# A change to a kernel

A Trainium2 kernel in raw Bass. Each change is traced through the code before it is run; then its result is given, and at the end why.

## The inputs

From the reference program:

~~~python
D_MODEL = 1024
BATCH = 1
SEQ = 512
DEPTH = 1
HEAD_DIM = 64
FOX_HEADS = 8
NSA_HEADS = 8
NSA_KV_GROUPS = 2
NSA_REP = NSA_HEADS // NSA_KV_GROUPS
CMP_BLOCK = 32
CMP_STRIDE = 16
CMP_HIDDEN = 256
SLC_BLOCK = 64
SLC_TOPK = 16
WINDOW = 512
Q_BLOCK = 128
REL_BUCKETS = 32
REL_MAX_DIST = 128
D_FF = 4 * D_MODEL
RMS_EPS = 1e-6
NEG_INF = -1e30
FORCED_SCORE = 1e4
SCALE = HEAD_DIM ** -0.5
FOX_W = FOX_HEADS * HEAD_DIM
NSA_W = NSA_HEADS * HEAD_DIM
KV_W = NSA_KV_GROUPS * HEAD_DIM
IN_SPLITS = (FOX_W, FOX_W, FOX_W, FOX_HEADS,
             NSA_W, KV_W, KV_W, KV_W, KV_W, KV_W, KV_W, 3 * NSA_HEADS,
             D_MODEL, D_MODEL)
IN_WIDTH = sum(IN_SPLITS)
GRID_W = 64
CTX_LEN = 256
N_HEADS = 8
N_KV_HEADS = 2
HEAD_DIM_2 = 128
ROPE_THETA = 10000.0
CONV_DIM = 512
CONV_WIDTH = 31
FFN_DIM = 2816
FFN_CONV_WIDTH = 3
EPS = 1e-6
Q_DIM = N_HEADS * HEAD_DIM_2
KV_DIM = N_KV_HEADS * HEAD_DIM_2
IN_DIM = Q_DIM + 2 * KV_DIM + 2 * CONV_DIM + 2 * D_MODEL
def setup_inputs(seed=0):
    out = dict(first_inputs(seed))
    for name, value in second_inputs(seed + 1).items():
        if name != "x":
            out[name + "_2"] = value
    return out
def setup_inputs(seed=0):
    import zlib
    import numpy as np
    out = dict(_drawn_inputs(seed))
    spreads = {}
    factors = {'g_attn': 3.253,
     'cmp_pe_k': 6.225,
     'ctx_2': 8.0,
     'c_ctx_2': 3.549,
     'b_mod_2': 2.823,
     'norm1_g_2': 8.0,
     'q_norm_g_2': 8.0,
     'k_norm_g_2': 8.0,
     'conv_dw_b_2': 22.118,
     'conv_ln_g_2': 34.257,
     'conv_ln_b_2': 33.24,
     'norm2_g_2': 8.0,
     'ffn_dw_b_2': 23.131,
     'final_g_2': 9.161}
    for name, (base, spread) in spreads.items():
        noise = np.random.default_rng([zlib.crc32(name.encode()), seed]).standard_normal(out[name].shape)
        drawn = base * np.exp(spread * noise) if base else spread * noise
        out[name] = __import__('jax').numpy.asarray(drawn.astype(out[name].dtype))
    for name, factor in factors.items():
        out[name] = (out[name] * factor).astype(out[name].dtype)
    return out
~~~

## The kernel

This version passes the check below. Parts that the changes do not touch are left out, as marked.

~~~python
from contextlib import ExitStack
import numpy as np
import concourse.bass as bass
from concourse import mybir
F32 = mybir.dt.float32
F32R = mybir.dt.float32r
ALU = mybir.AluOpType
ACT = mybir.ActivationFunctionType
AX = mybir.AxisListType.X
P = 128
T = 512
D = 1024
KT = D // P
NT = T // P
FOX_PAIRS = 4
# ... lines 16 to 19 left out
CW = 32
FF = 4 * D
CTX = 256
H2, KV2 = 8, 2
# ... lines 24 to 33 left out
RING = 4
AHEAD = 2
REL_W = 639
C_ID, C_ONE, C_ROW, C_EPS, C_MASK, C_FOLD, C_COS, C_SIN = 0, 128, 256, 257, 264, 392, 456, 968
# ... lines 38 to 50 left out
GROUPS += [("kv2", 4), ("glu", 8), ("q2", 8), ("gate2", 16), ("attn_out", 8), ("conv_out", 4), ("out2", 8)]
HID = [8, 8, 6]
for _c in range(3):
    GROUPS += [(f"up_{_c}", 2 * HID[_c]), (f"down_{_c}", 8)]
PROJ = ["kc", "vc", "q0", "q1", "q2", "q3", "k0", "k1", "k2", "k3", "low", "c0", "v0", "v1", "c1", "v2", "v3", "c2",
# ... lines 56 to 66 left out
BASE, PANELS = {}, 0
for _n, _w in GROUPS:
    BASE[_n] = PANELS
    PANELS += _w
COUNT = dict(GROUPS)
def build(nc, a, out):
# ... lines 73 to 76 left out
    def place(name, shape, dt, at=None):
        n = int(np.prod(shape[1:]))
        n = (n + 7) // 8 * 8
        if at is None:
            at = mark["at"]
            mark["at"] += n
        assert at + n <= room, (name, at, n, room)
        return nc.alloc_sbuf_tensor_at(name, list(shape), dt, offset=base0 + 4 * at)
    raw = place("raw", [P, RING, 8, P], F32)
    w_hi = place("w_hi", [P, RING, 8, P], F32R)
    w_lo = place("w_lo", [P, RING, 8, P], F32R, 0)
# ... lines 88 to 90 left out
    X = place("X", [P, KT, T], F32)
# ... lines 92 to 96 left out
    sq_acc = place("sq_acc", [P, T], F32)
# ... lines 98 to 116 left out
    cmp_at = pool + 16896
    pt_hi = place("pt_hi", [P, 1280], F32R, cmp_at)
    pt_lo = place("pt_lo", [P, 1280], F32R, cmp_at + 1280)
    bias = place("bias", [P, 2, T], F32, spare)
    hsum = place("hsum", [P, 2, 256], F32, spare + 1024)
    sb = [place(f"sb{n}", [P, 1280], F32, at)
          for n, at in enumerate((rstd_at, rstd_at + 1280, cmp_at + 3584))]
    nqs = place("nqs", [P, 8, T], F32R, x_at)
    HALF = [slice(0, 64), slice(64, 128)]
    CMP_ROWS = [slice(0, CW), slice(CW, 2 * CW)]
    o_hi_of = [t[:].rearrange("p (k h) n -> p k h n", h=2)[:, :, 0, :] for t in (qs, nqs)]
    o_lo_of = [t[:].rearrange("p (k h) n -> p k h n", h=2)[:, :, 1, :] for t in (qs, nqs)]
    kd = [place(f"kd{n}", [P, 2, T], F32R, at) for n, at in enumerate((cst_at + C_COS, cmp_at + 2560))]
    blk_f = place("blk_f", [P, 16, 64], F32, cmp_at)
    blk = [place(f"blk{j}", [P, 16, 2, 64], F32R, cmp_at + 1024 + 2048 * j) for j in range(2)]
# ... lines 132 to 136 left out
    nq_v = place("nq_v", [P, T], F32, cmp_at)
    w2k = place("w2k", [P, 2, P], F32, tmp_at + 1024)
    w2v = place("w2v", [P, 2, 64], F32, tmp_at + 1280)
    lf_a = place("lf_a", [8, T], F32, rstd_at)
# ... lines 141 to 143 left out
    r_mask = place("r_mask", [8, 640], F32, spare + 2816)
    rs1 = place("rs1", [P, T], F32, tmp_at + 1536)
    sm = {"at": small_at}
    def sml(name, shape, dt=F32):
        t = place(name, shape, dt, sm["at"])
# ... lines 149 to 155 stand in the diff
            return vs[:, :, 2 * j:2 * j + 2, part, :]
        return vns[:, j - 4, :, :, part, :]
    kc_hi = sml("kc_hi", [P, 2, CW], F32R)
    kc_lo = sml("kc_lo", [P, 2, CW], F32R)
    gate_t = sml("gate_t", [P, NT, 24])
    row_max = sml("row_max", [P, 3, 4])
    neg_max = sml("neg_max", [P, 3, 4])
# ... lines 163 to 165 left out
    p_cmp = [sml("p_cmp0", [P, NT, CW]), sml("p_cmp1", [P, NT, CW]), place("p_cmp2", [P, NT, CW], F32, cmp_at + 5376)]
    hid_c = place("hid_c", [P, 2, 64], F32, cmp_at + 5504)
# ... lines 168 to 186 left out
    q2_hi = place("q2_hi", [P, H2, T], F32R, pool)
    q2_lo = place("q2_lo", [P, H2, T], F32R, pool + 4096)
# ... lines 189 to 208 left out
    q_r = place("q_r", [P, H2, NT], F32, spare + 3600)
# ... lines 210 to 230 left out
    ps = nc.alloc_psum_tensor("ps", [P, 8, T], F32)
    scratch_c = nc.dram_tensor("scratch_c", (8, T), F32).ap()
    scratch_x = nc.dram_tensor("scratch_x", (P, KT, T), F32).ap()
    scratch_f = nc.dram_tensor("scratch_f", (H2, P, NT), F32).ap()
# ... lines 235 to 238 left out
    def sem(name):
        if name not in sems:
            sems[name] = nc.alloc_semaphore(name)
        return sems[name]
    landed = [sem(f"panel_landed_{s}") for s in range(RING)]
    hi_ready = sem("panel_hi_ready")
    lo_ready = sem("panel_lo_ready")
    used = sem("panel_used")
    bank_free = sem("bank_free")
# ... lines 248 to 257 left out
    chain_v, chain_s = sem("vector_step"), sem("scalar_step")
# ... lines 259 to 304 left out
        bank, at = ((1, 3 * P), (2, 0), (1, 0), (0, 0))[t]
# ... lines 306 to 343 left out
    UNITS, PAIRS = 2 * H2, KEYS2 // (2 * P)
    CONV_BANK = (2, 0, 2, 6)
    def s2(e):
        return ps[:, 0:3, :].rearrange("p b n -> p (b n)")[:, KEYS2 * e:KEYS2 * (e + 1)]
# ... lines 348 to 412 left out
    def _(gp):
# ... lines 414 to 516 left out
        for m in range(8):
            gp.wait_ge(bank_free, BASE["attn_out"] + m + 1 + 2)
            gp.dma_start(X[:, m, :], scratch_x[:, m, :]).then_inc(sem("x_moved"), 16)
    @block.scalar
    def _(act):
        step = {"n": 0}
        def split_hi(i, u, group):
# ... lines 524 to 526 left out
            act.activation(w_hi[:, slot], raw[:, slot], ACT.Copy).then_inc(hi_ready, 1)
        def chain(ins):
            ins.then_inc(chain_s, 1)
            step["n"] += 1
            act.wait_ge(chain_s, step["n"])
# ... lines 532 to 576 left out
        def panel_hi(n, b=KT):
            act.wait_ge(landed[n % RING], 16 * (n // RING + 1))
            act.wait_ge(used, n + 1)
            act.activation(w_hi[:, n % RING, 0:b, :], raw[:, n % RING, 0:b, :], ACT.Copy).then_inc(hi_ready, 1)
# ... lines 581 to 587 left out
        def first_hi(m):
            act.wait_ge(landed[m], 16)
            act.activation(w_hi[:, m], raw[:, m], ACT.Copy).then_inc(hi_ready, 1)
# ... lines 591 to 597 left out
        for f in range(KT):
            act.wait_ge(in_x[X_PART_OF[f]], 16 if f else 32)
            act.activation(h_hi[:, f, :], X[:, f, :], ACT.Copy, scale=vcol("g_attn", f)).then_inc(n_hi, 1)
            if f in (0, 2):
                act.wait_ge(sem(f"first_slices_{f}"), 16)
                act.activation(w_hi[:, 0:2, f:f + 2, :], raw[:, 0:2, f:f + 2, :], ACT.Copy).then_inc(sem("first_high"), 1)
            if f == 4:
                for n in range(2):
                    act.wait_ge(landed[n], 16)
                    act.activation(w_hi[:, n, 4:8, :], raw[:, n, 4:8, :], ACT.Copy).then_inc(sem("first_high"), 1)
# ... lines 608 to 656 left out
        def hi_turn(s, j):
# ... lines 658 to 664 left out
            act.activation(pt_hi[0:rows, at:at + w], ps[0:rows, 4 + r % 2, 0:w], ACT.Copy).then_inc(sem("pt_hi_done"), 1)
# ... lines 666 to 680 left out
        for n, name in enumerate(PROJ[2:], 2):
# ... lines 682 to 699 left out
            if name == "c0":
                act.wait_ge(sem("forget_z"), 1)
                chain(act.activation(lf_a[:], zf[:], ACT.Abs))
                chain(act.activation(lf_a[:], lf_a[:], ACT.Exp, scale=-1.0))
                act.activation(lf_a[:], lf_a[:], ACT.Ln, bias=cst[0:8, C_ONE:C_ONE + 1]).then_inc(sem("low_columns"), 1)
# ... lines 705 to 928 left out
        def q2_hi_part(m):
            act.wait_ge(sem("q_val"), 2 * m + 2)
            act.activation(q2_hi[:, m, :], tmp_v[:, m % 2, :], ACT.Copy).then_inc(sem("q_hi_done"), 1)
        panel_hi(BASE["q2"] + AHEAD)
        for m in range(H2):
            q2_out(m)
            if m + 1 < H2:
# ... lines 936 to 938 left out
        act.wait_ge(sem("q_aux"), H2)
        act.activation(q_r[:], ps[:, 7, 0:H2 * NT].rearrange("p (h t) -> p h t", t=NT), ACT.Sqrt, bias=eps128)\
# ... lines 941 to 948 left out
        def gate2_sigmoid(g):
            act.wait_ge(bank_free, BASE["gate2"] + g + 1 + 2)
            act.activation(z2[g], z2[g], ACT.Sigmoid).then_inc(sem("gate_sig"), 1)
        def exp2(w, e):
            if w >= UNITS:
# ... lines 954 to 960 stand in the diff
                           accum_out=row_sum[:, h % 2, t:t + 1]).then_inc(sem("exp2_done"), 1)
        def hi_turn2(w, j):
            if 0 <= w < UNITS:
                r = PAIRS * w + j
                act.wait_ge(sem("turned2"), r + 1)
# ... lines 966 to 968 left out
        def o2_hi(h):
            act.wait_ge(sem("o_normed"), h + 1)
            act.activation(q2_hi[:, h, :], o_n[:], ACT.Copy).then_inc(sem("o2_hi_done"), 1)
        for w in range(UNITS + 2):
# ... lines 973 to 976 left out
            if w == UNITS:
                gate2_sigmoid(0)
            if w >= UNITS - 2:
# ... lines 980 to 987 left out
            if w == UNITS:
# ... lines 989 to 992 left out
        for m in range(8):
            i, u = divmod(m, RING)
            split_hi(i, u, "attn_out")
# ... lines 996 to 1002 left out
            if m == 3:
                act.wait_ge(sem("ln_column"), 2)
                act.activation(rstd[:], ps[:, 4, :], ACT.Sqrt, scale=1.0 / (CONV_T * P), bias=eps).then_inc(sem("ln_rms"), 1)
            if m in (4, 5):
                for f in (2 * m - 8, 2 * m - 7):
                    act.wait_ge(sem("ln_scaled"), f + 1)
                    act.wait_ge(sem("yc_lo_done"), f - 1) if f > 1 else None
                    chain(act.activation(tmp_s[:, f % 2, :], tmp_v[:, f % 2, :], ACT.Silu, scale=vcol("ln_g", f),
# ... lines 1011 to 1085 left out
    def _(dve):
        step = {"n": 0}
        def chain(ins):
            ins.then_inc(chain_v, 1)
            step["n"] += 1
            dve.wait_ge(chain_v, step["n"])
        def split_lo(i, u, group):
            slot = (u + AHEAD) % RING
            dve.wait_ge(hi_ready, i * RING + (BASE[group] + u + AHEAD + 1))
            dve.tensor_tensor(w_lo[:, slot], raw[:, slot], w_hi[:, slot].bitcast(F32), ALU.subtract).then_inc(lo_ready, 1)
        def low_panel():
            n, low = AT["low"], slice(32, 64)
            dve.wait_ge(hi_ready, n + 1)
            dve.tensor_tensor(w_hi[:, n % RING, :, low], raw[:, n % RING, :, low], w_hi[:, n % RING, :, low].bitcast(F32),
                              ALU.subtract).then_inc(lo_ready, 1)
# ... lines 1101 to 1107 left out
        def panel_lo(n, also=0, b=KT):
            dve.wait_ge(hi_ready, n + 1)
            dve.tensor_tensor(w_lo[:, n % RING, 0:b, :], raw[:, n % RING, 0:b, :], w_hi[:, n % RING, 0:b, :].bitcast(F32),
                              ALU.subtract)\
               .then_inc(lo_ready, 1 + also)
        dve.sem_inc(used, RING)
# ... lines 1114 to 1119 stand in the diff
            dve.wait_ge(n_hi, f + 1)
            dve.scalar_tensor_tensor(h_lo[:, f, :], X[:, f, :], vcol("g_attn", f), h_hi[:, f, :].bitcast(F32),
                                     ALU.mult, ALU.subtract).then_inc(n_lo, 1)
            if f in (0, 2):
                two = (slice(0, P), slice(0, 2), slice(f, f + 2))
                dve.wait_ge(sem("first_high"), f // 2 + 1)
                dve.tensor_tensor(w_lo[two], raw[two], w_hi[two].bitcast(F32), ALU.subtract).then_inc(sem("first_low"), 1)
            if f == 4:
                for n in range(2):
                    dve.wait_ge(sem("first_high"), n + 3)
                    dve.tensor_tensor(w_lo[:, n, 4:8, :], raw[:, n, 4:8, :], w_hi[:, n, 4:8, :].bitcast(F32), ALU.subtract)\
                       .then_inc(sem("first_low"), 1)
        dve.sem_inc(lo_ready, 2)
        for f in range(KT):
            dve.wait_ge(n_sq, f + 1)
            if f == 0:
                dve.tensor_copy(sq_acc[:], tmp_v[:, 0, :]).then_inc(n_acc, 1)
            else:
                dve.wait_ge(n_acc, f)
                dve.tensor_tensor(sq_acc[:], sq_acc[:], tmp_v[:, f % 2, :], ALU.add).then_inc(n_acc, 1)
# ... lines 1140 to 1144 left out
        chain(dve.reciprocal(rs1[:], rs1[:]))
        def blk_raw(kv, part):
# ... lines 1147 to 1154 left out
            dst = blk_f[64 * par:64 * par + 64, :, CW * g:CW * g + NCB]
            dve.tensor_tensor(dst, src, rms, ALU.mult).then_inc(sem("blk_raw"), 1)
        def blk_place(kv):
            pe = vec[:, V_AT["pe_v" if kv else "pe_k"]:V_AT["pe_v" if kv else "pe_k"] + 16]
            dve.wait_ge(sem("blk_raw"), 4 * kv + 4)
            for g in range(2):
                dst = blk_f[:, :, CW * g:CW * g + NCB]
# ... lines 1162 to 1192 left out
        for n, name in enumerate(PROJ[2:NONE], 2):
# ... lines 1194 to 1199 left out
            if name == "s0":
                dve.wait_ge(sem("rows_turned"), 1)
                chain(dve.tensor_copy(gate_t[:], ps[:, 7, 0:P].rearrange("p (t h) -> p t h", h=32)[:, :, 8:32]))
                dve.tensor_scalar(gate_t[:, 0, 0:24:3], gate_t[:, 0, 0:24:3], cst[:, C_ROW:C_ROW + 1], None, ALU.mult)\
                   .then_inc(sem("gate_t_ready"), 1)
            if name == "low":
                dve.wait_ge(used, done(n))
                dve.tensor_tensor(low_v[:], ps[0:32, BANK[name], :], rs1[0:32, :], ALU.mult)
                chain(dve.tensor_tensor(low_l[:], ps[32:64, BANK[name], :], rs1[32:64, :], ALU.mult))
                dve.tensor_tensor(low_v[:], low_v[:], low_l[:], ALU.add).then_inc(sem("proj_val"), 1)
                dve.wait_ge(sem("proj_val"), ORDER["low"] + 1)
                dve.tensor_scalar(zf[:], low_v[0:8, :], bf[:, 0:1], None, ALU.add).then_inc(sem("forget_z"), 1)
# ... lines 1212 to 1214 left out
                BETWEEN[name]()
            if name in SPLITS and name != "n3":
                proj_low(name)
            if name == "v1":
                dve.wait_ge(sem("forget_z"), 1)
# ... lines 1220 to 1226 stand in the diff
            if name == "q2":
                dve.wait_ge(in_small, 64)
                dve.wait_ge(sem("rel_out"), 1)
                dve.scalar_tensor_tensor(r8[:, 0:T], ps[0:8, 5, :], S8, r_mask[:, 0:T], ALU.mult, ALU.add)\
                   .then_inc(sem("rel_rows"), 1)
                dve.scalar_tensor_tensor(r8[:, T:640], ps[0:8, 6, 0:P], S8, r_mask[:, T:640], ALU.mult, ALU.add)\
                   .then_inc(sem("rel_rows"), 1)
            if name == "n1":
                dve.wait_ge(sem("compressed_hi"), 1)
                dve.tensor_tensor(kc_lo[:], ps[:, 6, P:P + 2 * CW].rearrange("p (g c) -> p g c", g=2), kc_hi[:].bitcast(F32),
# ... lines 1237 to 1245 left out
        def score(s, t):
# ... lines 1247 to 1260 left out
            dve.tensor_tensor_reduce(out=buf, in0=score_ps(s, t, w), in1=add, scale=-1.0 / S8, scalar=3e38,
                                     op0=ALU.add, op1=ALU.min, accum_out=neg_max[:, s % 3, t:t + 1])\
               .then_inc(sem("scored"), 1)
        def normalize_factor(s):
# ... lines 1265 to 1269 left out
            chain(dve.reciprocal(f, row_sum[:, s % 3, :]))
            if b is not None:
                head = p + NSA_PAIRS * half
                f2 = factor2[:, s % 3, :]
                chain(dve.tensor_tensor(f2, f, gate_t[:, :, 3 * head + b], ALU.mult))
                f = f2
            if kind == "cmp":
                p = p_cmp[big_of[s]]
                dve.tensor_tensor(p[:], p[:], f.unsqueeze(2).to_broadcast([P, NT, CW]), ALU.mult).then_inc(sem("normed"), 1)
# ... lines 1279 to 1287 left out
        def lo_turn(s, j):
# ... lines 1289 to 1293 left out
            low = pt_hi[CMP_ROWS[1], at:at + w] if inst[s][0] == "cmp" else pt_lo[:, at:at + w]
            dve.tensor_tensor(low, ps[0:rows, 4 + r % 2, 0:w],
                              pt_hi[0:rows, at:at + w].bitcast(F32), ALU.subtract).then_inc(sem("pt_lo_done"), 1)
        def o_lo(s):
# ... lines 1298 to 1301 left out
            hi, lo = o_hi_of[p // FOX_PAIRS], o_lo_of[p // FOX_PAIRS]
# ... lines 1303 to 1305 left out
            dve.tensor_tensor(lo[r, p % 4, :], o_sum[r, :], hi[r, p % 4, :].bitcast(F32), ALU.subtract)\
# ... lines 1307 to 1321 left out
        def gate_at(s, *slots):
            for n in slots:
                if (s, n) in GATE_ENDS:
                    gate_out(GATE_ENDS[s, n])
        def beside_first(s):
# ... lines 1327 to 1329 left out
            else:
                dve.wait_ge(sem("compressed_hi"), 2)
                for r in CMP_ROWS:
                    ins = dve.tensor_tensor(vcs[r, :, 1, :], ps[0:CW, 7, P:2 * P].rearrange("p (g d) -> p g d", g=2),
                                            vcs[0:CW, :, 0, :].bitcast(F32), ALU.subtract)
                ins.then_inc(sem("compressed_lo"), 1)
        def gate_low(s):
            for g in gates_ended(s) if s < NI + 2 else []:
                panel_lo(BASE["gate"] + g + AHEAD)
        def fox_step(s):
            score(s, 0)
# ... lines 1341 to 1351 stand in the diff
            normalize_tiles(s - 1, (2,))
            lo_turn(s - 2, 2)
            lo_turn(s - 2, 3)
            normalize_tiles(s - 1, (3,))
            gate_at(s, 3)
            o_lo(s - 3)
            score(s, 3)
            gate_at(s, 4)
            gate_low(s)
        def cmp_step(s):
# ... lines 1362 to 1364 left out
            gate_at(s, 0)
            score(s, 0)
            score(s, 1)
            gate_at(s, 1)
# ... lines 1369 to 1372 left out
            gate_at(s, 2)
# ... lines 1374 to 1377 left out
            gate_at(s, 3)
            gate_low(s)
        def slc_step(s):
            score(s, 0)
            lo_turn(s - 2, 0)
            gate_at(s, 0)
# ... lines 1384 to 1386 left out
            gate_at(s, 1)
            normalize_factor(s - 1)
            gate_at(s, 2)
            score(s, 2)
            gate_at(s, 3)
# ... lines 1392 to 1398 left out
        def win_step(s):
            gate_at(s, 0)
# ... lines 1401 to 1404 left out
            gate_at(s, 1)
# ... lines 1406 to 1408 left out
            gate_at(s, 2)
# ... lines 1410 to 1419 left out
            gate_at(s, 3)
# ... lines 1421 to 1442 left out
        for m in range(8):
# ... lines 1444 to 1448 left out
            chain(dve.tensor_tensor(tmp_s[:, 1, :], ps[:, b + 1, :], gate_z[m + 8][:], ALU.mult))
# ... lines 1450 to 1453 left out
        def add_squares(group, name, also=None):
            k = NORMS[name]
            def total_of(f):
                dve.wait_ge(n_sq, 8 * k + f + 1)
                if f == 0:
                    dve.tensor_copy(sq_acc[:], tmp_s[:, 0, :]).then_inc(n_acc, 1)
                else:
                    dve.wait_ge(n_acc, 8 * k + f)
                    dve.tensor_tensor(sq_acc[:], sq_acc[:], tmp_s[:, f % 2, :], ALU.add).then_inc(n_acc, 1)
# ... lines 1463 to 1470 left out
        def square_sum(name, at, c):
            dve.wait_ge(n_sq, SQ_BASE[name] + at + 1)
            if at == 0:
                dve.tensor_copy(sq_acc[:, c], tmp_s[:, 0, c]).then_inc(n_acc, 1)
            else:
                dve.wait_ge(n_acc, SQ_BASE[name] + at)
                dve.tensor_tensor(sq_acc[:, c], sq_acc[:, c], tmp_s[:, at % 2, c], ALU.add).then_inc(n_acc, 1)
# ... lines 1478 to 1589 left out
        def both_sums(f):
            k = NORMS["norm2"]
            dve.wait_ge(n_sq, 8 * k + f + 1)
            if f == 0:
                dve.tensor_copy(sq_acc[:], tmp_s[:, 0, :]).then_inc(n_acc, 1)
                dve.wait_ge(sem("plain_square"), 1)
                dve.tensor_copy(rstd[:], tmp_v[:, 0, :]).then_inc(sem("plain_sum"), 1)
            else:
                dve.wait_ge(n_acc, 8 * k + f)
                dve.tensor_tensor(sq_acc[:], sq_acc[:], tmp_s[:, f % 2, :], ALU.add).then_inc(n_acc, 1)
# ... lines 1600 to 1627 left out
        def diagonal(name, dst):
            dve.wait_ge(n_rms, SUMS[name] + 1)
            chain(dve.reciprocal(r_col[:], r_col[:]))
            dve.tensor_tensor(dst.rearrange("p (t q) -> p t q", q=P), cst[:, C_ID:C_ID + P].unsqueeze(1).to_broadcast([P, NT, P]),
                              r_col[:].unsqueeze(2).to_broadcast([P, NT, P]), ALU.mult).then_inc(sem("diagonal"), 1)
        diagonal("norm2", sq_acc[:])
# ... lines 1634 to 1657 left out
        def k_tail(n):
            dve.wait_ge(sem("h_rms"), n + 1)
            if n == 0:
                chain(dve.reciprocal(kc_sq[:], kc_sq[:]))
# ... lines 1662 to 1664 left out
            chain(dve.reciprocal(k_sq[:, n - 1, :], k_sq[:, n - 1, :]))
        def k_turn(n):
            u = n - 1
            chain(dve.tensor_tensor(k_rot[:, u, :], k_rot[:, u, :], cst[:, C_SIN:C_SIN + T], ALU.mult))
            chain(dve.tensor_tensor(k_g[:, u, :], k_g[:, u, :], cst[:, C_COS:C_COS + T], ALU.mult))
            chain(dve.tensor_tensor(k_g[:, u, :], k_g[:, u, :], k_rot[:, u, :], ALU.add))
# ... lines 1671 to 1722 left out
        def q2_low(m):
            dve.wait_ge(sem("q_hi_done"), m + 1)
            dve.tensor_tensor(q2_lo[:, m, :], tmp_v[:, m % 2, :], q2_hi[:, m, :].bitcast(F32), ALU.subtract)\
               .then_inc(sem("q_lo_done"), 1)
        panel_lo(BASE["q2"] + AHEAD)
        for m in range(H2):
            q2_tail(m)
# ... lines 1730 to 1741 stand in the diff
                dve.wait_ge(sem("pt2_hi_done"), r + 1)
                dve.tensor_tensor(pt2_lo[:, r % 2, :], ps[:, 4 + r % 2, :], pt2_hi[:, r % 2, :].bitcast(F32), ALU.subtract)\
                   .then_inc(sem("pt2_lo_done"), 1)
        def factor2_of(w):
            if w >= UNITS or w % 2 == 0:
                return
            h = w // 2
            dve.wait_ge(sem("exp2_done"), 2 * (w + 1))
# ... lines 1750 to 1758 left out
        def o2_lo(h):
            dve.wait_ge(sem("o2_hi_done"), h + 1)
            dve.tensor_tensor(q2_lo[:, h, :], o_n[:], q2_hi[:, h, :].bitcast(F32), ALU.subtract).then_inc(sem("o2_done"), 1)
# ... lines 1762 to 1770 left out
        def taps_at(w, n):
            conv_taps(sum(c for at, c in TAPS_AT.items() if at < (w, n)), TAPS_AT.get((w, n), 0))
        def ln_sums():
            dve.wait_ge(sem("conv_step"), CONV_T * DVE_TAPS)
            dve.wait_ge(sem("o_normed"), H2)
            chain(dve.tensor_tensor(sq_acc[:], conv[:, 0, :], conv[:, 1, :], ALU.add))
            chain(dve.tensor_tensor(sq_acc[:], sq_acc[:], conv[:, 2, :], ALU.add))
            dve.tensor_tensor(sq_acc[:], sq_acc[:], conv[:, 3, :], ALU.add).then_inc(sem("ln_summed"), 1)
        taps_at(-1, 0)
# ... lines 1780 to 1797 stand in the diff
                panel_lo(BASE["gate2"] + w + AHEAD)
            taps_at(w, 3)
            if w == UNITS + 1:
                ln_sums()
            if w >= 3 and w % 2 and w != UNITS - 1:
                o2_lo((w - 3) // 2)
        def ln_center():
            dve.wait_ge(sem("ln_column"), 1)
            chain(dve.tensor_scalar(rstd[:], ps[:, 4, :], 1.0 / (CONV_T * P), None, ALU.mult))
            for f in range(CONV_T):
                dve.tensor_tensor(conv[:, f, :], conv[:, f, :], rstd[:], ALU.subtract).then_inc(sem("ln_centered"), 1)
        def ln_squares():
            for f in range(CONV_T):
                dve.wait_ge(sem("ln_sq"), f + 1)
                if f == 0:
                    dve.tensor_copy(sq_acc[:], tmp_s[:, 0, :]).then_inc(sem("ln_sq_summed"), 1)
                else:
                    dve.wait_ge(sem("ln_sq_summed"), f)
                    dve.tensor_tensor(sq_acc[:], sq_acc[:], tmp_s[:, f % 2, :], ALU.add).then_inc(sem("ln_sq_summed"), 1)
# ... lines 1817 to 1824 left out
        for m in range(8):
            i, u = divmod(m, RING)
            split_lo(i, u, "attn_out")
            dve.wait_ge(used, done(BASE["attn_out"] + m))
# ... lines 1829 to 1834 left out
            if m == 3:
                dve.wait_ge(sem("ln_rms"), 1)
                chain(dve.reciprocal(rstd[:], rstd[:]))
# ... lines 1838 to 1849 left out
        for u in range(RING):
# ... lines 1851 to 1855 left out
            chain(dve.tensor_tensor(tmp_s[:], ps[:, b:b + 2, :], z2_two[u][:], ALU.mult))
# ... lines 1857 to 1859 left out
        for n in range(2):
            f = 2 * RING - 2 + n
            chain(dve.tensor_tensor(tmp_s[:, n, :], ps[:, b + n, :], z2_two[RING - 1][:, n, :], ALU.mult))
# ... lines 1863 to 1958 left out
    def _(pe):
        ident, ones = cst[:, C_ID:C_ID + P], cst[:, C_ONE:C_ONE + P]
        def panel(i, u, group, out, blocks, hi, lo, N=T, ready=None, last=True, first=True, free=None, at_four=None):
            if first:
                pe.wait_ge(lo_ready, i * RING + (BASE[group] + u + 1))
                pe.wait_ge(bank_free, i * RING + (BASE[group] + u + 1) if free is None else free)
            for b, k in blocks:
                if b == 4 and at_four:
                    at_four()
                if ready is not None and u == 0:
                    pe.wait_ge(*ready(k))
                start, stop = (b, k) == blocks[0], (b, k) == blocks[-1]
                pe.matmul(out, w_hi[:, u, b, :], hi[:, k, :N], start=start, stop=False)
                pe.matmul(out, w_hi[:, u, b, :], lo[:, k, :N], start=False, stop=False)
                ins = pe.matmul(out, w_lo[:, u, b, :], hi[:, k, :N], start=False, stop=stop)
                if stop and last:
                    ins.then_inc(used, 1)
        ALL = [(k, k) for k in range(KT)]
        def panels(group, ready=None, hi=h_hi, lo=h_lo, blocks=ALL, start=0):
            loop(pe, group, lambda i, u, ahead: panel(i, u, group, ps[:, u % 2, :], blocks, hi, lo, ready=ready), start)
        def half_panel(n, bank, half, hi=h_hi, lo=h_lo, blocks=ALL, ready=None, at_four=None):
            c, u = TOKENS[half], n % RING
            pe.wait_ge(lo_ready, n + 1) if half == 0 else None
            for b, k in blocks:
                if b == 4 and at_four:
                    at_four()
                if ready is not None:
                    pe.wait_ge(*ready(k))
# ... lines 1987 to 1991 left out
        def half_sum(name, half):
            pe.wait_ge(n_acc, SQ_BASE[name] + 8 + 4 * half)
            if name == "norm_ffn":
                for t in range(2 * half, 2 * half + 2):
                    ins = pe.matmul(ps[:, 4, t:t + 1], sq_acc[:, t * P:(t + 1) * P], ones[:, 0:1], start=True, stop=True,
                                    skip_group_check=True)
                ins.then_inc(n_sum, 1)
                return
            pe.matmul(ps[:, 4, TOKENS[half]], ones, sq_acc[:, TOKENS[half]], start=True, stop=True).then_inc(n_sum, 1)
# ... lines 2001 to 2004 left out
        def by_halves(group, name, ready, hi, lo, blocks):
            for m in range(4):
                panel(0, m, group, ps[:, m % 2, :], blocks, hi, lo, ready=ready)
            for m in range(4, 8):
                pe.wait_ge(bank_free, BASE[group] + HALF_FREE[m])
                half_panel(BASE[group] + m, m - 4, 0, hi, lo, blocks, ready if m == 4 else None).then_inc(sem("half_out"), 1)
# ... lines 2011 to 2016 left out
        def column_sum(name, N):
            pe.wait_ge(n_acc, 8 * (NORMS[name] + 1))
            pe.matmul(ps[:, 4, :N], ones, sq_acc[:, :N], start=True, stop=True).then_inc(n_sum, 1)
# ... lines 2020 to 2023 left out
        def first_two():
            for k in range(KT):
# ... lines 2026 to 2031 left out
                for n in range(2):
                    out, hi, lo = ps[:, 2 + n, :], w_hi[:, n, k, :], w_lo[:, n, k, :]
# ... lines 2034 to 2045 left out
        def project(n, out, inside=None):
            pe.wait_ge(lo_ready, n + 1)
            for k in range(KT):
                hi, lo = w_hi[:, n % RING, k, :], w_lo[:, n % RING, k, :]
# ... lines 2050 to 2055 left out
        def project_low():
            n = AT["low"]
            pe.wait_ge(lo_ready, n + 1)
# ... lines 2059 to 2064 left out
        def first_sum():
            pe.wait_ge(in_c, 16)
            pe.wait_ge(n_acc, KT)
            pe.matmul(ps[:, 4, :], ones, sq_acc[:], start=True, stop=True, skip_group_check=True).then_inc(n_sum, 1)
# ... lines 2069 to 2085 left out
        def compress(n):
            kv, c = divmod(int(PROJ[n][1]), 4)
            pe.wait_ge(lo_ready, n + 1)
            pe.wait_ge(sem("blk_lo_done"), kv + 1)
            for j in range(4):
                both = blk[kv][:, 4 * c + j].rearrange("p a n -> p (a n)")
                for w in (w_hi, w_lo):
                    ins = pe.matmul(ps[:, 2 + kv, 0:256], both, w[:, n % RING, 2 * j:2 * j + 2, :].rearrange("p a n -> p (a n)"),
                                    start=c == 0 and j == 0 and w is w_hi, stop=c == 3 and j == 3 and w is w_lo)
# ... lines 2095 to 2139 left out
        def qk(s, t):
# ... lines 2141 to 2161 left out
            pe.matmul(out, q[:, c], kh[:, 0:w], start=True, stop=False, skip_group_check=True)
            ins = pe.matmul(out, q[:, c], kl[:, 0:w], start=False, stop=not fox, skip_group_check=True)
            if fox:
                ins = pe.matmul(out[:, w - P:w], cst_r[:, 0:P], cst_r[:, P:2 * P], start=False, stop=True,
                                skip_group_check=True)
            ins.then_inc(sem("qk_done"), 1)
        def turn_p(s, j):
# ... lines 2169 to 2175 left out
            if inst[s][0] == "cmp":
                for t in range(NT):
                    ins = pe.transpose(ps[0:CW, 4 + r % 2, t * P:(t + 1) * P], p_cmp[big_of[s]][:, t, :], ident)
# ... lines 2179 to 2183 left out
        def pv(s, j):
# ... lines 2185 to 2191 left out
            elif kind == "cmp":
                v = vcs[:, half]
# ... lines 2194 to 2197 left out
            if s == 0 and j == 0:
                pe.wait_ge(sem("compressed_lo"), 2)
            begin = head_start(s) and j == 0
            end = head_end(s) and j == turns(s)[-1]
            if begin and head_of(s) >= 2:
# ... lines 2203 to 2209 stand in the diff
            pe.matmul(out, v, pt_lo[0:rows, at:at + w], start=False, stop=end, skip_group_check=True)\
              .then_inc(sem("pv_done"), 1)
        def gate_fill(s, slot):
            if (s, slot) not in GATE_FILL:
                return
            g, k = GATE_FILL[s, slot]
            n = BASE["gate"] + g
            if k == 0:
                pe.wait_ge(lo_ready, n + 1)
                pe.wait_ge(bank_free, n + 2) if g else None
            hi, lo = w_hi[:, n % RING, k, :], w_lo[:, n % RING, k, :]
            pe.matmul(ps[:, 3, :], hi, h_hi[:, k, :], start=k == 0, stop=False, skip_group_check=True)
            pe.matmul(ps[:, 3, :], hi, h_lo[:, k, :], start=False, stop=False, skip_group_check=True)
            ins = pe.matmul(ps[:, 3, :], lo, h_hi[:, k, :], start=False, stop=k == KT - 1, skip_group_check=True)
# ... lines 2224 to 2229 left out
        def compressed_values():
            pe.wait_ge(sem("cmp_hidden"), 2)
            for g in range(2):
                for f in range(2):
                    ins = pe.matmul(ps[0:CW, 7, P + 64 * g:P + 64 * g + 64], hid_c[:, f, CW * g:CW * g + CW], w2v[:, f, :],
# ... lines 2235 to 2307 left out
        def branch_half(m, nsa, blocks):
            b, u = 2 * (m % 2) + nsa, m % RING
            for k in blocks:
                at = 4 * nsa + k
                pe.matmul(ps[:, b, :], w_hi[:, u, at, :], o_hi_of[nsa][:, k, :], start=k == 0, stop=False, skip_group_check=True)
                pe.matmul(ps[:, b, :], w_hi[:, u, at, :], o_lo_of[nsa][:, k, :], start=False, stop=False, skip_group_check=True)
                ins = pe.matmul(ps[:, b, :], w_lo[:, u, at, :], o_hi_of[nsa][:, k, :], start=False, stop=k == 3,
                                skip_group_check=True)
# ... lines 2316 to 2332 left out
        def last_turns():
            last = NI - 1
            pe.wait_ge(lo_ready, BASE["branch"] + 1)
# ... lines 2336 to 2360 left out
        for m in range(1, 8):
            pe.wait_ge(lo_ready, BASE["branch"] + m + 1)
# ... lines 2363 to 2366 left out
        for c in range(4):
            if c in (0, 3):
                for m in range(8):
# ... lines 2370 to 2373 left out
                    if c == 3 and m == 2:
                        pe.wait_ge(sem("ctx_acc"), KT)
                        pe.matmul(ps[:, 6, :CTX], ones, c_acc[:], start=True, stop=True).then_inc(sem("ctx_sum"), 1)
# ... lines 2377 to 2384 left out
        def spread(n, bank, diag):
            pe.wait_ge(sem("diagonal"), n)
            pe.matmul(ps[:, bank, :], ones, diag, start=True, stop=True, skip_group_check=True).then_inc(sem("factor_spread"), 1)
        def ctx_part(u, at_four=None):
            pe.wait_ge(lo_ready, BASE["kv2"] + u + 1)
# ... lines 2390 to 2400 left out
        def x_part(u, at_four=None):
            pe.wait_ge(sem("ctx_out"), 2)
            panel(0, u, "kv2", ps[:, 3 if u == 2 else 0, :], ALL, h_hi, h_lo, free=BASE["kv2"] + u, at_four=at_four)
        def x_pair():
            pe.wait_ge(lo_ready, BASE["kv2"] + 2)
            pe.wait_ge(bank_free, BASE["kv2"] + 2)
            for k in range(KT):
                pe.wait_ge(*normed("norm2")(k))
                for u in range(2):
                    out, hi, lo = ps[:, u, :], w_hi[:, u, k, :], w_lo[:, u, k, :]
                    pe.matmul(out, hi, h_hi[:, k, :], start=k == 0, stop=False, skip_group_check=True)
                    pe.matmul(out, hi, h_lo[:, k, :], start=False, stop=False, skip_group_check=True)
                    ins = pe.matmul(out, lo, h_hi[:, k, :], start=False, stop=k == KT - 1, skip_group_check=True)
                    if k == KT - 1:
                        ins.then_inc(used, 1)
        def k_aux(n):
            if n == 0:
                pe.wait_ge(sem("ctx_out"), KV2)
                pe.wait_ge(n_rms, SUMS["norm2"] + 1)
                pe.matmul(ps[:, 4, :], ones, kc_sq[:].rearrange("p u n -> p (u n)"), start=True, stop=True).then_inc(sem("h_aux"), 1)
# ... lines 2421 to 2425 left out
            pe.matmul(ps[:, 2 + 2 * u, :], ones, k_sq[:, u, :], start=True, stop=True).then_inc(sem("h_aux"), 1)
# ... lines 2427 to 2437 left out
        token_sums(sq_acc)
        ctx_part(1, lambda: spread(1, 4, sq_acc[:]))
# ... lines 2440 to 2450 left out
        for m in range(8):
# ... lines 2452 to 2455 left out
            panel(m // RING, m % RING, "glu", ps[:, 1 - m % 2, :], ALL, h_hi, h_lo, free=free if m else None)
# ... lines 2457 to 2461 left out
        def q_aux(m):
            pe.wait_ge(bank_free, BASE["q2"] + m + 1 + 2)
            for t in range(NT):
                ins = pe.matmul(ps[:, 7, NT * m + t:NT * m + t + 1], q_sq[:, m % 2, t * P:(t + 1) * P], ones[:, 0:1],
                                start=True, stop=True)
            ins.then_inc(sem("q_aux"), 1)
        def gate2_fill(g, k):
            n = BASE["gate2"] + g
            if k == 0:
                pe.wait_ge(lo_ready, n + 1)
                pe.wait_ge(bank_free, n + 2 if g else n + 1)
            hi, lo = w_hi[:, n % RING, k, :], w_lo[:, n % RING, k, :]
            pe.matmul(ps[:, 3, :], hi, h_hi[:, k, :], start=k == 0, stop=False)
            pe.matmul(ps[:, 3, :], hi, h_lo[:, k, :], start=False, stop=False)
            ins = pe.matmul(ps[:, 3, :], lo, h_hi[:, k, :], start=False, stop=k == KT - 1)
# ... lines 2477 to 2483 left out
        for m in range(H2 + 1):
            if m < H2:
                i, u = divmod(m, RING)
                panel(i, u, "q2", ps[:, 1 - u % 2, :], ALL, h_hi, h_lo, free=None if m else BASE["q2"])
            if m == H2:
# ... lines 2489 to 2497 left out
        def qk2(w, e):
            if w >= UNITS:
# ... lines 2500 to 2504 left out
                pe.wait_ge(sem("exp2_done"), 2 * w)
            pe.wait_ge(sem("q_lo_done"), h + 1)
            g, t = h // (H2 // KV2), 2 * (w % 2) + e
            c = slice(t * P, (t + 1) * P)
            for k0, k1 in S2_RUNS[e]:
                out = s2(e)[:, k0:k1]
                pe.matmul(out, q2_hi[:, h, c], k2_hi[:, g, k0:k1], start=True, stop=False, skip_group_check=True)
                pe.matmul(out, q2_hi[:, h, c], k2_lo[:, g, k0:k1], start=False, stop=False, skip_group_check=True)
                ins = pe.matmul(out, q2_lo[:, h, c], k2_hi[:, g, k0:k1], start=False, stop=True, skip_group_check=True)
# ... lines 2514 to 2518 left out
                pe.wait_ge(sem("exp2_done"), 2 * (w + 1))
# ... lines 2520 to 2526 left out
        def pv2(w, j):
# ... lines 2528 to 2532 left out
            g = h // (H2 // KV2)
            out = ps[:, 6 + h % 2, 2 * P * (w % 2):2 * P * (w % 2 + 1)]
            c = slice(g * P, (g + 1) * P)
            pe.wait_ge(sem("pt2_lo_done"), r + 1)
            for n in range(2):
                k, q = 2 * j + n, slice(2 * P * n, 2 * P * (n + 1))
                pe.matmul(out, v2_hi[:, k, c], pt2_hi[:, r % 2, q], start=k == 0, stop=False, skip_group_check=True)
# ... lines 2540 to 2565 stand in the diff
        pe.wait_ge(sem("yc_lo_done"), CONV_T)
        for u in range(RING):
            b = CONV_BANK[u]
            panel(0, u, "conv_out", ps[:, b, :], [(k, k) for k in range(4)], yc_hi, yc_lo, last=False,
                  free=None if u else BASE["conv_out"])
            panel(0, u, "conv_out", ps[:, b + 1, :], [(4 + k, k) for k in range(4)], yc_hi, yc_lo, first=False)
        by_halves("out2", "norm_ffn", lambda k: (bank_free, BASE["conv_out"] + k // 2 + 1 + 2) if k < 6 else (sem("last_merged"), k - 5), h_hi, h_lo, ALL)
        for m in range(4):
            pe.wait_ge(bank_free, BASE["up_0"] + m - 1)
            half_panel(BASE["up_0"] + m, m, 0, ready=(lambda k: (n_lo, 24 + k + 1)) if m == 0 else None,
# ... lines 2576 to 2578 left out
        for m in range(4):
            half_panel(BASE["up_0"] + m, m, 1, ready=(lambda k: (n_lo, 32 + k + 1)) if m == 0 else None).then_inc(used, 1)
        panels("up_0", start=1)
        for c in range(3):
            if c:
                panels(f"up_{c}")
            blocks, ready = [(k, k) for k in range(HID[c])], evacuated(f"up_{c}", 2)
            if c < 2:
                panels(f"down_{c}", ready, f_hi, f_lo, blocks)
            else:
                by_halves("down_2", "final2", ready, f_hi, f_lo, blocks)
# ... lines 2590 to 2598 left out
        for t, c in enumerate(ends):
            pe.matmul(ps[:, t, 0:1], sq_acc[:, c], ones[:, 0:1], start=True, stop=False, skip_group_check=True)
# ... lines 2601 to 2604 left out
        for t, c in enumerate(ends):
            ins = pe.matmul(ps[:, t, 0:1], tmp_s[:, 1, c], ones[:, 0:1], start=False, stop=True, skip_group_check=True)
# ... lines 2607 to 2613 left out
def host_layout(i):
# ... lines 2615 to 2646 left out
    part["attn_out"], part["out2"] = tiles(g["w_attn_out_2"][0]), tiles(g["w_out_2"][0])
    up, down, at = g["w_up_2"][0], g["w_down_2"][0], 0
# ... lines 2649 to 2719 left out
~~~

## The check

Each version is built for the chip and then run in the instruction-level simulator with its race detector on. The run must end, and the outputs must be finite and agree with the reference within bounds. A version can fail by a data race, a semaphore race, a deadlock, NaN or inf, wrong values, a read of memory that it has not written, or a refusal by the build. The simulator fills memory that was never written with NaN and refuses most reads of bytes that still belong to an earlier tile.

## Change 1, to the kernel above

~~~diff
--- before.py
+++ after.py
@@ -149,7 +149,7 @@
         sm["at"] += (int(np.prod(shape[1:])) + 7) // 8 * 8
         assert sm["at"] <= small_at + 632, (name, sm["at"] - small_at)
         return t
-    vcs = place("vcs", [2 * CW, 2, 2, 64], F32R, cmp_at + 5120)
+    vcs = place("vcs", [P, 2, 2, 64], F32R, cmp_at + 5120)
     o_sum = place("o_sum", [P, T], F32, spare + 1024)
     def v_part(j, part):
         if j < 4:
@@ -954,7 +954,7 @@
                 return
             if w >= 2 and e == 0:
                 act.wait_ge(sem("turned2"), PAIRS * (w - 1))
-            act.wait_ge(sem("neg_max2"), 2 * w + 2)
+            act.wait_ge(sem("neg_max2"), w + 2 if w else e + 1)
             h, t = w // 2, 2 * (w % 2) + e
             act.activation(probs[:, w % 2, e, :], s2(e), ACT.Exp, bias=neg_max[:, w % 2, e:e + 1],
                            scale=q_r[:, h, t:t + 1],
@@ -1114,6 +1114,7 @@
         dve.sem_inc(bank_free, 2)
         for b in range(3):
             dve.memset(p_cmp[b][:], 0.0)
+        dve.memset(vcs[2 * CW:P].rearrange("p g a d -> p (g a d)").bitcast(F32), 0.0)
         dve.memset(blk_f[:].rearrange("p j (g c) -> p (j g) c", c=CW)[:, :, NCB:CW], 0.0).then_inc(setup, 1)
         dve.wait_ge(in_x[0], 32)
         for f in range(KT):
@@ -1220,7 +1221,9 @@
                 dve.wait_ge(sem("low_columns"), 1)
                 chain(dve.scalar_tensor_tensor(zf[:], zf[:], 0.0, lf_a[:], ALU.min, ALU.subtract))
                 chain(dve.tensor_scalar(zf[:], zf[:], -S8, None, ALU.mult))
-                chain(dve.memset(lf_a[:], 1.0))
+                dve.memset(lf_a[:], 1.0).then_inc(sem("forget_z"), 1)
+            if name == "c1":
+                dve.wait_ge(sem("forget_z"), 2)
                 dve.tensor_tensor_scan(cum[:], lf_a[:], zf[:], 0.0, ALU.mult, ALU.add).then_inc(sem("c_summed"), 1)
             if name in TURN_AFTER:
                 v_out(TURN_AFTER[name])
@@ -1341,11 +1344,11 @@
             lo_turn(s - 2, 0)
             lo_turn(s - 2, 1)
             beside_first(s) if s < 2 else None
+            gate_at(s, 0, 1) if s != 1 else None
             o_add(s - 3)
-            gate_at(s, 0, 1) if s != 1 else None
             score(s, 1)
+            gate_at(s, 0, 1) if s == 1 else None
             score(s, 2)
-            gate_at(s, 0, 1) if s == 1 else None
             normalize_factor(s - 1)
             normalize_tiles(s - 1, (0, 1))
             gate_at(s, 2)
@@ -1730,12 +1733,18 @@
             if m + 1 < H2:
                 panel_lo(BASE["q2"] + m + 1 + AHEAD)
             q2_low(m)
-        def row_max2(w, e):
+        def row_max2(w):
             if w < UNITS:
                 dve.wait_ge(sem("qk2_done"), 2 * w + 2)
-                h, t, m = w // 2, 2 * (w % 2) + e, neg_max[:, w % 2, e:e + 1]
-                chain(dve.tensor_reduce(m, s2(e), AX, ALU.max, negate=True))
-                dve.tensor_tensor(m, m, q_r[:, h, t:t + 1], ALU.mult).then_inc(sem("neg_max2"), 1)
+                h, t, m = w // 2, 2 * (w % 2), neg_max[:, w % 2, 0:2]
+                for e in range(2):
+                    ins = dve.tensor_reduce(neg_max[:, w % 2, e:e + 1], s2(e), AX, ALU.max, negate=True)
+                    if w == 0:
+                        chain(ins)
+                        dve.tensor_tensor(m[:, e:e + 1], m[:, e:e + 1], q_r[:, h, e:e + 1], ALU.mult).then_inc(sem("neg_max2"), 1)
+                if w:
+                    chain(ins)
+                    dve.tensor_tensor(m, m, q_r[:, h, t:t + 2], ALU.mult).then_inc(sem("neg_max2"), 1)
         def lo_turn2(w, j):
             if 0 <= w < UNITS:
                 r = PAIRS * w + j
@@ -1780,18 +1789,19 @@
         dve.wait_ge(sem("q_rms"), 1)
         chain(dve.reciprocal(q_r[:], q_r[:]))
         for w in range(UNITS + 2):
-            taps_at(w, 0) if w < UNITS else None
+            taps_at(w, 0) if w <= 12 else None
             lo_turn2(w - 1, 0)
             lo_turn2(w - 1, 1)
+            taps_at(w, 0) if 12 < w < UNITS else None
             if w == UNITS:
                 o2_lo(H2 - 2)
                 taps_at(w, 0)
-            row_max2(w, 0)
-            row_max2(w, 1)
+            row_max2(w)
+            lo_turn2(w - 1, 2) if w >= 13 else None
             if w >= 3 and w % 2:
                 o_norm((w - 3) // 2)
             taps_at(w, 1)
-            lo_turn2(w - 1, 2)
+            lo_turn2(w - 1, 2) if w < 13 else None
             factor2_of(w)
             taps_at(w, 2)
             if w < 16:
@@ -2203,7 +2213,7 @@
                 pe.wait_ge(sem("o_summed"), head_of(s) - 1)
             pe.wait_ge(sem("pt_lo_done"), r + 1)
             if kind == "cmp":
-                pe.matmul(out, v, pt_hi[0:2 * CW, at:at + w], start=begin, stop=end, skip_group_check=True)\
+                pe.matmul(out, v, pt_hi[:, at:at + w], start=begin, stop=end, skip_group_check=True)\
                   .then_inc(sem("pv_done"), 1)
                 return
             pe.matmul(out, v, pt_hi[0:rows, at:at + w], start=begin, stop=False, skip_group_check=True)
@@ -2540,26 +2550,44 @@
                 pe.matmul(out, v2_hi[:, k, c], pt2_lo[:, r % 2, q], start=False, stop=False, skip_group_check=True)
                 ins = pe.matmul(out, v2_lo[:, k, c], pt2_hi[:, r % 2, q], start=False, stop=k == 5, skip_group_check=True)
             ins.then_inc(sem("pv2_done"), 1)
+        def attn_heads(m, heads):
+            n = BASE["attn_out"] + m
+            for k in heads:
+                if k == 0:
+                    pe.wait_ge(lo_ready, n + 1)
+                    pe.wait_ge(bank_free, BASE["attn_out"] + 1)
+                pe.wait_ge(sem("o2_done"), k + 1)
+                hi, lo = w_hi[:, n % RING, k, :], w_lo[:, n % RING, k, :]
+                pe.matmul(ps[:, m, :], hi, q2_hi[:, k, :], start=k == 0, stop=False, skip_group_check=True)
+                pe.matmul(ps[:, m, :], hi, q2_lo[:, k, :], start=False, stop=False, skip_group_check=True)
+                ins = pe.matmul(ps[:, m, :], lo, q2_hi[:, k, :], start=False, stop=k == H2 - 1, skip_group_check=True)
+                if k == H2 - 1:
+                    ins.then_inc(used, 1)
         for w in range(UNITS + 1):
             turn_p2(w - 1, 0)
             turn_p2(w - 1, 1)
             qk2(w, 0)
             qk2(w, 1)
+            attn_heads(0, range(0, 3)) if w == UNITS else None
             gate2_run(w, 0)
             pv2(w - 1, 0)
             gate2_run(w, 1)
             turn_p2(w - 1, 2)
+            attn_heads(0, range(3, 6)) if w == UNITS else None
             gate2_run(w, 2)
             pv2(w - 1, 1)
             gate2_run(w, 3)
             pv2(w - 1, 2)
             gate2_run(w, 4)
-        for m in range(8):
+        attn_heads(0, (6,))
+        attn_heads(1, range(0, 6))
+        attn_heads(0, (7,))
+        pe.wait_ge(sem("ln_summed"), 1)
+        pe.matmul(ps[:, 4, :], ones, sq_acc[:], start=True, stop=True).then_inc(sem("ln_column"), 1)
+        attn_heads(1, range(6, 8))
+        for m in range(2, 8):
             i, u = divmod(m, RING)
-            panel(i, u, "attn_out", ps[:, u % 2, :], ALL, q2_hi, q2_lo, ready=lambda k: (sem("o2_done"), k + 1))
-            if m == 0:
-                pe.wait_ge(sem("ln_summed"), 1)
-                pe.matmul(ps[:, 4, :], ones, sq_acc[:], start=True, stop=True).then_inc(sem("ln_column"), 1)
+            panel(i, u, "attn_out", ps[:, u % 2, :], ALL, q2_hi, q2_lo)
             if m == 2:
                 pe.wait_ge(sem("ln_sq_summed"), CONV_T)
                 pe.matmul(ps[:, 4, :], ones, sq_acc[:], start=True, stop=True).then_inc(sem("ln_column"), 1)
~~~

### Trace

1. The hunks in order.
 - `vcs` grows from 64 to 128 partitions at `cmp_at + 5120`.
 - The ACT wait on `neg_max2` becomes `w + 2 if w else e + 1`.
 - A DVE memset zeroes `vcs[64:128]`.
 - The forget-gate scan moves from `v1` to `c1`, with a second increment of `forget_z`.
 - In `fox_step`, `gate_at(s, 0, 1)` moves around `o_add` and `score`.
 - `row_max2` handles both tiles in one call and changes its `neg_max2` increments.
 - `taps_at(w, 0)` and `lo_turn2(w - 1, 2)` move for late units.
 - The cmp `pv` matmul reads all 128 rows of `pt_hi`.
 - `attn_heads` starts attn_out panels 0 and 1 early, in banks 0 and 1, and the `ln_column` matmul moves.

2. `vcs` space. Words per partition stay 2*2*64 = 256, so it spans 5120..5376. `blk[1]` spans 3072..5120 and `p_cmp2` starts at 5376. The neighbours in print do not overlap it. Lines 132 to 136 are left out and are not guessed at.

3. Is every row of the widened matmul written? The stationary `vcs[:, half]` has rows 0..63 from the compressed-value writes and rows 64..127 from the memset, which starts at partition 64, a quadrant start, through an F32 view. The moving `pt_hi[:, at:at + w]` has rows 64..127 that the cmp turn does not write (`hi_turn` writes `0:rows`, `lo_turn` writes 32:64). Those bytes lie in 0..1280 from `cmp_at`. `blk_f` covers 0..1024 and `blk[0]` covers 1024..3072 of the same bytes. Every cmp trip, the first included, finds earlier finite probabilities there, since the fox turns run first and write `pt_hi` on all 128 rows. Zero times a finite value adds nothing, so neither NaN nor a change of value arises.

4. Is the wider read ordered? The PE waits `pt_lo_done` at r + 1, which follows `pt_hi_done` for the same turn, which follows every earlier ACT write of `pt_hi`. An overwrite of a slot is held by the waits in `hi_turn`, whose lines are left out; the same columns were protected before for rows 0..63. The `vcs` memset comes ahead of the `blk_f` memset with `.then_inc(setup, 1)` on the same in-order DVE queue, far ahead of `compressed_lo`.

5. `neg_max2` counts. DVE at w = 0 increments twice (1, 2), then once per unit: w = 1 reaches 3, w = 7 reaches 9, w = 15 reaches 17. ACT waits 1 and 2 at w = 0, then 3, 9 and 17. They agree. For w > 0 the two reduces carry one `chain` on the second before the multiply reads both columns. DVE is strict FIFO, and the passing `low_v`/`low_l` pair has that same form, with an instruction between writer and reader. A rewrite of `neg_max[:, w % 2]` waits `qk2_done`, and `qk2` waits `exp2_done` at 2w, so the older bias has been read.

6. Does w = 0 lose an exclusion? Before, `exp2(0, 0)` waited 2, after both reduces. Now it waits 1, while DVE goes on to reduce `s2(1)`. With KEYS2 = 256 + 512 = 768, `s2(0)` is bank 0 plus columns 0..255 of bank 1, and `s2(1)` is columns 256..511 of bank 1 plus bank 2. So ACT may read bank 1 while DVE reads other columns of bank 1. The bytes are disjoint and both accesses are reads, so it is no data race in the byte sense. The Trainium skill's PSUM page does count ScalarE-read against VectorE-read on one bank and quadrant as a collision. The Exp starts with bank 0's 512 columns and the reduce starts in bank 1, so the overlap depends on pace: the reduce leaves bank 1 after 256 of its elements at 0.96 GHz (about 267 ns), while ACT needs 512 elements at 1.2 GHz (about 427 ns) to reach it. The DVE start trails the multiply by its own instruction latency. Streaming rates thus tend to separate the two, but no semaphore does. This stays an open risk.

7. `forget_z`. Increments are `low` (1) and the memset at `v1` (2). Waiters for 1 are unaffected; the `c1` wait for 2 comes on the same queue after `v1`, as PROJ lists `v1` then `c1`. `zf` is chained before, and `lf_a` is guarded by the new increment. `c_summed` is now raised one step later; its waiters are left out.

8. `gate_at` order. Could `o_add(s - 3)` be needed by the PE before the gate ends? `pv` at a head start waits `o_summed` at `head_of(s) - 1`, two heads back, which an earlier step supplies. For s = 1 the gate moves ahead of `score(1, 2)`; the PE slot order is left out, so no cycle can be shown.

9. Late units. At w = 13, `lo_turn2(12, 2)` now precedes `o_norm(5)`. The PE reaches `turn_p2(12, 2)` after `pv2(12, 0)`, head 6, whose bank 6 was last used by head 4, normed at w = 11. At w = 15, head 7 needs head 5, normed at w = 13. The PE side does not need the delayed `o_norm`. The ACT order between `o2_hi` and `hi_turn2` is left out. Taps keep ascending order.

10. `attn_heads` at w = 16. `turn_p2(15, 0)` is issued first and, going by the wait `exp2_done` at 2*(w + 1) = 32, all exponentials have left banks 0 and 1. `lo_ready` for panels 0 and 1 comes from DVE at w = 14 and 15. Heads 0..5 have `o2_done` by w = 13. Head 6 follows `o2_lo(6)` at w = 16, and head 7 follows w = 17, needing `pv2(15, 2)`, which precedes it on the PE. No cycle forms.

11. Banks and counts. Gate2 fills bank 3, turns use 4 and 5, pv2 uses 6 and 7, so the open groups in 0 and 1 stay apart. `used` rises for panel 0 before panel 1, after the last gate. Panel 2 waits `bank_free` BASE + 3, so bank 0 has been evacuated. The removed `ready` waits are covered: head 7 waited `o2_done` at 8 earlier on the PE. `ln_column` uses bank 4 after the last turn's low part was awaited by `pv2`, and needs `ln_summed`, which DVE raises before `o2_lo(7)`, already awaited.

12. Weighing. Counts, coverage and order close wherever the lines are printed. The riskiest new access is the ACT read of `s2(0)` beside the DVE read of `s2(1)` in bank 1 at w = 0. No line closes it; it is a pair of reads on disjoint bytes that pace tends to keep apart. Next is the 128-row `pt_hi` read, closed by the zero memset and the fox turns' earlier writes of `pt_hi`. The forecast is a pass, with a bank conflict as the main alternative.

Verdict before the run: it passes the check (chance of passing: 64 in 100).

### Result

The version failed with a data race.

~~~text
PsumBankConflict: PSUM bank conflict (core 0): Activation READ(ps) and the earlier DVE READ(ps) both use PSUM bank 1, partitions 0-31, and nothing orders them: the earlier instruction is DVE instruction #1237 and engine Activation is only synchronized with DVE instructions through #1236.
Prior Instruction I-5586 : DVE TensorReduce out=[dt.float32@neg_max_107_set+1:[[12, 128], [1, 1]]] in=[dt.float32@ps_set+768:[[4096, 128], [1, 768]]] op=AluOpType.max axis=AxisListType.X negate=True  update:S[vector_step]++1
Current Instruction I-2416 : ACT Activation wait:S[neg_max2]>=1 out=[dt.float32@probs_174_set:[[3072, 128], [1, 768]], dt.float32@row_sum_108_set:[[12, 128], [1, 1]]] in=[dt.float32@ps_set:[[4096, 128], [1, 768]], dt.float32@neg_max_107_set:[[12, 128], [1, 1]], dt.float32@q_r_165_set:[[32, 128], [1, 1]], 0] func=ActivationFunctionType.Exp  update:S[exp2_done]++1
~~~

## Trying a fix

Step 6 of the trace found it. ACT I-2416, let through by `neg_max2` >= 1, reads `ps` words 0..767; DVE I-5586, `vector_step`, reads 768..1535; both touch bank 1. ACT is ordered only through #1236, before reduce #1237. The wait must cover both reduces at w = 0.

~~~diff
--- before.py
+++ after.py
@@ -955,5 +955,5 @@
             if w >= 2 and e == 0:
                 act.wait_ge(sem("turned2"), PAIRS * (w - 1))
-            act.wait_ge(sem("neg_max2"), w + 2 if w else e + 1)
+            act.wait_ge(sem("neg_max2"), w + 2)
             h, t = w // 2, 2 * (w % 2) + e
             act.activation(probs[:, w % 2, e, :], s2(e), ACT.Exp, bias=neg_max[:, w % 2, e:e + 1],
~~~

At w = 0 the second multiply raises `neg_max2` to 2 after the second reduce has completed through `chain`, so both Exps start after both reads. Later units still wait 3 to 17, the counts DVE reaches. DVE needs no Exp between the two increments, so no cycle arises. The remaining risk is a second fault hidden so far, in the widened `pt_hi` read or in `attn_heads`, whose neighbours are partly left out. Chance of passing: 85 in 100.

The patched version passed the check.

The run confirms that a wait for 2 at w = 0 orders both reduces before the first Exp; the patched version was not run on a chip. It cures the fault and gives up the overlap of the first Exp with the second reduce. "The wait must cover both reduces" is too strong: the second reduce could instead wait for the first Exp. The separate multiplies at w = 0 could now be merged, if the one multiply raises `neg_max2` by 2 or every wait is lowered by one.

## Why change 1 failed

The Trainium skill's PSUM page counts two engines on one bank and quadrant at once as a collision, two reads at disjoint columns included. Before the change `2 * w + 2` kept both reduces ahead of the first Exp.

On a chip overlapping reads would raise an error and mostly return wrong data; whether these two overlap in time is not settled (not run).

The trace in hindsight. Step 6 found the very pair and then let it go. It wrote "The bytes are disjoint and both accesses are reads, so it is no data race in the byte sense", although the check fails an unordered PSUM bank conflict as a data race, as the result shows. It then set streaming rates (about 267 ns against 427 ns) in place of an order, while stating that "no semaphore does" separate the two. The check asks whether anything orders the accesses, not how fast they run.

Step 12 repeated the error by ranking an unclosed conflict below a pass. Its "Counts, coverage and order close wherever the lines are printed" is false for the order, since the lines of this pair are printed. Step 5's counts are right, but agreeing counts show only that the waits end. The patched version passed with that one wait changed, so no second fault lay behind it in this check.

To carry over. When a wait between two engines that use PSUM is loosened, check that semaphores still order every two accesses by different engines to the same bank and quadrant, reads and disjoint columns included; estimated speeds do not count as an order.
